# A change to a kernel

A Trainium2 kernel in raw Bass. Each change is traced through the code before it is run; then its result is given, and at the end why.

## The inputs

From the reference program:

~~~python
D_MODEL = 1024
BATCH = 1
SEQ = 512
DEPTH = 1
CHUNK = 64
Q_BLOCK = 128
MEM_TOKENS = 256
D_MIX = D_MODEL
RWKV_HEAD = 64
RWKV_WIDTH = D_MIX // 2
RWKV_HEADS = RWKV_WIDTH // RWKV_HEAD
DECAY_LORA = 64
AAA_LORA = 64
GATE_LORA = 128
RWKV_COLS = 3 * RWKV_WIDTH + DECAY_LORA + AAA_LORA + GATE_LORA
GN_EPS = 64e-5
DIFF_WIDTH = D_MIX - RWKV_WIDTH
DIFF_HEADS = 4
DIFF_VDIM = DIFF_WIDTH // DIFF_HEADS
DIFF_QKDIM = DIFF_VDIM // 2
DIFF_COLS = 3 * DIFF_WIDTH
D_IN_TOTAL = RWKV_COLS + DIFF_COLS
MEM_HEADS = 4
MEM_HEAD_DIM = D_MODEL // MEM_HEADS
D_FF = 4 * D_MODEL
RMS_EPS = 1e-5
NEG_INF = -1e30
DEPTH_2 = 2
HEAD_DIM = 128
EPS = 1e-6
N_HEADS_A = 4
A_WIDTH = N_HEADS_A * HEAD_DIM
IDX_HEADS = 8
IDX_DIM = 64
IDX_TOPK_MAX = 256
N_HEADS_B = 4
GLA_DK = 64
GLA_DV = 128
GLA_GATE_RANK = 16
GLA_TAU = 16.0
B_WIDTH = N_HEADS_B * GLA_DV
N_HEADS_C = 8
C_WIDTH = N_HEADS_C * HEAD_DIM
SB_QBLOCK = 128
ROPE_THETA = 500000.0
ROPE_FRACTION = 4
D_FF_2 = 4 * D_MODEL
def setup_inputs(seed=0):
    out = dict(first_inputs(seed))
    for name, value in second_inputs(seed + 1).items():
        if name != "x":
            out[name + "_2"] = value
    return out
def setup_inputs(seed=0):
    import zlib
    import numpy as np
    out = dict(_drawn_inputs(seed))
    spreads = {}
    factors = {'a0': 2.705,
     'k_k': 2.719,
     'lnx_b': 4.222,
     'norm_mem_w': 6.081,
     'norm_src_w': 4.614,
     'gq_a_2': 8.0,
     'gk_a_2': 8.0,
     'g_gla_2': 6.909,
     'gq_c_2': 8.0,
     'gk_c_2': 8.0}
    for name, (base, spread) in spreads.items():
        noise = np.random.default_rng([zlib.crc32(name.encode()), seed]).standard_normal(out[name].shape)
        drawn = base * np.exp(spread * noise) if base else spread * noise
        out[name] = __import__('jax').numpy.asarray(drawn.astype(out[name].dtype))
    for name, factor in factors.items():
        out[name] = (out[name] * factor).astype(out[name].dtype)
    return out
~~~

## The kernel

This version passes the check below. Parts that the changes do not touch are left out, as marked.

~~~python
from contextlib import ExitStack
import math
import numpy as np
import concourse.bass as bass
from concourse import mybir
F32 = mybir.dt.float32
F32R = mybir.dt.float32r
ACT = mybir.ActivationFunctionType
ALU = mybir.AluOpType
AX = mybir.AxisListType
LN_EXP = "natural_log_exp_and_others"
P = 128
S = 512
KT = 8
TT = S // P
# ... lines 16 to 18 left out
DEC = math.exp(-0.5)
# ... lines 20 to 63 left out
KK_SCALE = 65536.0
# ... lines 65 to 81 left out
        half = rot // 2
# ... lines 83 to 121 left out
        self.sems, self.own, self.n, self.latest = sems, own, {}, None
    def inc(self, name=None):
        name = name or self.own
        self.n[name] = self.n.get(name, 0) + 1
        self.latest = (self.sems[name], self.n[name])
        return self.sems[name], 1
def build(nc, x_d, mem_d, w_d, c_d, v_d, out_d):
    ctx = ExitStack()
    with ctx:
# ... lines 131 to 144 left out
        AR, AR_PARTS = sb_both("AR", [P, NA, S])
        C = sb("C", [P, N_CONST])
        V = sb("V", [P, N_VEC])
        SM = sb("SM", [P, 192])
        PB = [ctx.enter_context(nc.psum_tensor(f"PB{i}", [P, S], F32)) for i in range(8)]
        names = ["w_used", "w_round", "w_split", "x_hi", "x_lo", "vt_ev", "vt_tr", "hid_sq", "hid_hi", "half_h", "act_step",
# ... lines 151 to 160 stand in the diff
                 "gla_out", "g_ede", "ke_in", "ke_tr", "ke_ev", "kv2_mm", "sh_ev", "go_mm", "go_sq", "go_nm", "go_ln", "go_rs",
                 "go_ev", "c_sq", "c_nm", "c_rs", "c_sc", "c_rln", "c_abs", "c_exp", "c_l", "c_nl", "c_la", "c_prob"]
        sems = {n: ctx.enter_context(nc.semaphore(n)) for n in names}
        x_in = [ctx.enter_context(nc.semaphore(f"x_in{i}")) for i in range(KT // 2)]
        slot_loaded = [ctx.enter_context(nc.semaphore(f"slot_loaded{i}")) for i in range(RING)]
        def cst(name, a=0, b=None):
            o, n = CO[name]
            return C[:, o + a:o + (n if b is None else b)]
        def vec(name, a=0, b=None):
            o, n = VO[name]
            return V[:, o + a:o + (n if b is None else b)]
        def sc(name):
            return cst("scalars", SC[name], SC[name] + 1)
        flat = AR[:, :, :].rearrange("p a n -> p (a n)")
        PW = S + 1
# ... lines 176 to 186 stand in the diff
        MAH, MAL, RL = arr(0, 16), arr(16, 32), AR[:, 59:61, :]
        STEPS = {"diff": [(h, t) for h in range(4) for t in range(TT)],
# ... lines 189 to 203 left out
        LAMP, LAME, NLAM, SUBW, KA1 = SM[:, 0:2], SM[:, 2:4], SM[:, 4:5], SM[:, 5:6], SM[:, 6:10]
        ECH = SM[:, 16:48].rearrange("p (a c) -> p a c", c=8)
# ... lines 206 to 211 left out
        def tile(t):
            return slice(t * P, (t + 1) * P)
        def pk(a, n=1, w=None):
            return AR[:, a:a + n, :].rearrange("p a (h n) -> p (a h) n", n=w)
        AQ_, BQ_, TU_, X_, L_ = ((41, 43), (45, 47), (49, 21), 51, (52, 53))
# ... lines 217 to 224 stand in the diff
        MT, MN = mview[:, 0:8, :], mview[:, 8:16, :]
# ... lines 226 to 243 left out
        def x_lo(x, k):
            plane = 40 + k if x == "mo" else k if x == "oc" else 48 + k if x == "mlp1" else None
            return MNL[:, k, :] if x == "src" else HNR[:, k, :] if plane is None else arr(plane, plane + 1)[:, 0, :]
        IQ, IK, MISC = AR[:, 0:4, :], AR[:, 4, :], AR[:, 47, :]
        QA, KA, VA = AR[:, 6:10, :], AR[:, 10:14, :], AR[:, 14:18, :]
        GQ, GK, GV, OG = AR[:, 18:20, :], AR[:, 20:22, :], AR[:, 22:26, :], AR[:, 26:30, :]
        SCORE, RLU, T1 = AR[:, 30:34, :], AR[:, 35:37, :], AR[:, 37, :]
        WORK, EQ = AR[:, 35, :], AR[:, 36, :]
# ... lines 252 to 255 left out
        GE = [AR[:, 44:46, :], AR[:, 46:48, :]]
        GQE, GKE, ATT = AR[:, 48:50, :], AR[:, 50:52, :], AR[:, 52:56, :]
        GEB, GED = AR[:, 0:2, :], AR[:, 2:4, :]
        GKT = AR[:, 38:40, :].rearrange("p a (t n) -> p (a t) n", n=256)
# ... lines 260 to 267 left out
        VT = {"diff": 0, "mem": 4, "ab": 12, "c": 20}
        EV2 = 50
        EV3 = EV2 + 13
        QK_AT, V_AT = range(10, 26, 2), range(11, 26, 2)
# ... lines 272 to 277 stand in the diff
        def rope_plane(j):
# ... lines 279 to 315 left out
        def _(act):
# ... lines 317 to 322 left out
            def f(out, in_, func, **k):
                return act.activation(out, in_, func, **k)
# ... lines 325 to 343 left out
            def used(name, i):
                act.wait_ge(sems["w_used"], UNIT[name] + i + 1)
# ... lines 346 to 354 left out
            act.wait_ge(sems["lam_mm"], 1)
# ... lines 356 to 365 left out
                act.wait_ge(sems["prep_mm"], p + 1)
                f(SIG[:, p, :], PB[4 + p][:, :], ACT.Sigmoid, bias=vec("w0", p, p + 1)).then_inc(*A.inc("prep_act"))
            for p in range(4):
                act.wait_ge(sems["prep_mm"], 4 + p + 1)
                f(AG[:, p, :], PB[4 + p][:, :], ACT.Sigmoid, bias=vec("a0", p, p + 1)).then_inc(*A.inc("prep_act"))
            for p in range(4):
                act.wait_ge(sems["prep_mm"], 8 + p + 1)
                f(GT[:, p, :], PB[4 + p][:, :], ACT.Copy).then_inc(*A.inc("prep_act"))
            for m in range(4):
                used("diff_q", m)
# ... lines 376 to 402 stand in the diff
                if j >= 2:
                    act.wait_ge(sems["pv_mm"], b + j - 1)
                f(PT_of(name)[:, j % 2, 0:n * P], PB[bank][:, 0:n * P], ACT.Copy).then_inc(*A.inc("tr_ev"))
            steps = STEPS["diff"]
            for i in range(len(steps) + LAG + 1):
                if i < len(steps):
                    w = (steps[i][1] + 1) * P
                    act.wait_ge(sems["sc_max"], i + 1)
                    if i >= 3:
                        act.wait_ge(sems["tr_mm"], i - 2)
# ... lines 413 to 418 stand in the diff
                if 0 <= j < len(steps) and steps[j][1] == TT - 1:
                    h = steps[j][0]
                    act.wait_ge(sems["pv_mm"], j + 1)
                    f(HN[:, 4 + h, :], PB[2 + h % 2][:, :], ACT.Copy).then_inc(*A.inc("od_ev"))
# ... lines 423 to 446 left out
            act.wait_ge(sems["sc_mm"], len(STEPS["diff"]))
# ... lines 448 to 468 left out
                act.wait_ge(sems["p1_mm"], t + 1)
                f(P1, PB[6][:, :].rearrange("p (a n) -> p a n", n=P), ACT.Copy).then_inc(*A.inc("p1_ev"))
                level_ev(t, 4)
                act.wait_ge(sems["ta_mm"], t + 1)
# ... lines 473 to 475 left out
                act.wait_ge(sems["w1_mm"], t + 1)
# ... lines 477 to 509 left out
                    f(MV[:, :, tile(m)], PB[m % 4][:, 0:MEM].rearrange("p (t n) -> p t n", t=2), ACT.Copy).then_inc(*A.inc("vt_ev"))
                if m:
                    act.wait_ge(sems["vt_tr"], VT["mem"] + m)
# ... lines 513 to 523 left out
                    act.wait_ge(sems["sc_max"], b + i + 1)
# ... lines 525 to 584 left out
            for i in range(30):
                if i == 10:
                    token_rs(0)
                if i - 1 in V_AT:
                    n = V_AT.index(i - 1)
                    act.wait_ge(sems["vt_tr"], VT["ab"] + n + 1)
                    scaled_tokens(v_plane(n), 2)
                if i < 5 or i in V_AT:
# ... lines 593 to 598 stand in the diff
                if i == 7:
                    for p in range(2):
                        act.wait_ge(sems["gate_in"], p + 1)
                        f(GE[1][:, p, :], GE[0][:, p, :], ACT.Abs).then_inc(*A.inc())
                    act.wait_ge(*A.latest)
                    f(GE[1], GE[1], ACT.Exp, scale=-1.0).then_inc(*A.inc())
# ... lines 605 to 622 left out
                if i in LEVEL_AT and LEVEL_AT[i] < 7:
                    l = LEVEL_AT[i] + 1
                    act.wait_ge(sems["lv_d"], l)
                    f(GE[l % 2], GE[l % 2], ACT.Abs).then_inc(*A.inc())
                    act.wait_ge(*A.latest)
                    f(GE[l % 2], GE[l % 2], ACT.Exp, scale=-1.0 / 16).then_inc(*A.inc("lv_e"))
                if i == 12:
# ... lines 630 to 640 stand in the diff
                        f(GSQ[:, h, :], PB[4 + h][:, :], ACT.Square).then_inc(*A.inc("go_sq"))
            act.preload_act_table_set(LN_EXP)
            for h in range(4):
                act.wait_ge(sems["go_nm"], h + 1)
                f(GSQ[:, h, :], PB[2 + h % 2][:, :], ACT.Ln, scale=1.0 / P, bias=sc("eps2")).then_inc(*A.inc("go_ln"))
# ... lines 646 to 656 left out
                    act.wait_ge(sems["sc_max"], b + i + 1)
# ... lines 658 to 695 left out
                    act.wait_ge(sems["sc_mm"], b + i + 1)
# ... lines 697 to 719 left out
                    act.wait_ge(sems["vt_tr"], VT["c"] + r // 2)
# ... lines 721 to 747 left out
        def _(dve):
            D = Count(sems, "dve_step")
# ... lines 750 to 754 left out
            def tt(out, a, b, op):
                return dve.tensor_tensor(out, a, b, op)
            def stt(out, a, scalar, b, op0, op1):
                return dve.scalar_tensor_tensor(out, a, scalar, b, op0, op1)
            def ts(out, a, s1, s2, op0, op1=None):
                if op1 is None:
                    return dve.tensor_scalar(out, a, s1, None, op0)
                return dve.tensor_scalar(out, a, s1, s2, op0, op1)
# ... lines 763 to 837 left out
            dve.wait_ge(sems["lam_exp"], 1)
            tt(NLAM, LAME[:, 1:2], LAME[:, 0:1], ALU.subtract).then_inc(*D.inc())
            dve.wait_ge(*D.latest)
            ts(NLAM, NLAM, 0.2, None, ALU.subtract).then_inc(*D.inc())
# ... lines 842 to 850 stand in the diff
                shift(K0 + p)
            dve.wait_ge(*D.latest)
            for p in range(4):
# ... lines 854 to 892 stand in the diff
            for i in range(len(steps) + 2):
                if i < len(steps):
                    w = (steps[i][1] + 1) * P
                    dve.wait_ge(sems["sc_mm"], i + 1)
                    banks = [PB[4 + 2 * (i % 2)], PB[5 + 2 * (i % 2)]]
# ... lines 898 to 903 left out
                if 0 <= j < len(steps):
                    w = (steps[j][1] + 1) * P
                    p1, p2 = PR1[j % 3][:, 0:w], PR2[j % 3][:, 0:w]
                    dve.wait_ge(sems["sc_exp"], 2 * (j + 1))
                    dve.reciprocal(recip(j, 0, 2), psum_of(j, 0, 2)).then_inc(*D.inc())
                    dve.wait_ge(*D.latest)
                    ts(p2, p2, recip(j, 1), NLAM, ALU.mult, ALU.mult).then_inc(*D.inc())
                    dve.wait_ge(*D.latest)
                    stt(p1, p1, recip(j, 0), p2, ALU.mult, ALU.add).then_inc(*D.inc("prob"))
# ... lines 913 to 920 stand in the diff
                o = CO[name][0]
                return C[:, o:o + P].rearrange("p (k n) -> p k n", k=2).unsqueeze(2).to_broadcast([P, 2, 4, 64])
            eye8 = cst("eye64").unsqueeze(1).to_broadcast([P, 8, 64])
# ... lines 924 to 934 left out
            def first_inverse(t):
                dve.wait_ge(sems["tu_mm"], t + 1)
                dst = [AR[:, TU_[t % 2]:TU_[t % 2] + 2, 256 * q:256 * q + 256].rearrange("p k (e n) -> p k e n", n=64) for q in range(2)]
# ... lines 938 to 947 left out
            def correction(t, l):
                dve.wait_ge(sems["lv_x"], 5 * t + l + 1)
# ... lines 950 to 967 stand in the diff
            fade(0)
            decays(0)
            first_inverse(0)
            masked(0, "aq", AQ_[0], (3, 7), "m_strict")
            lower(0, 0)
            masked(0, "bq", BQ_[0], (1, 6), "m_strict")
            for t in range(TT):
                correction(t, 0)
                if t:
                    innovation(2 * t - 2)
# ... lines 978 to 1029 left out
                    dve.wait_ge(sems["sc_mm"], BASE["mem"] + i + 1)
# ... lines 1031 to 1080 left out
            def evict(i):
                dst, s_ = ((MISC, 1.0) if i == 5 else (GQ[:, i - 6, :], 0.125) if i < 8 else (GK[:, i - 8, :], 1.0) if i < 10 else
                           (rope_plane(5 + QK_AT.index(i)), 1.0) if i in QK_AT else (OG[:, i - 26, :], 1.0))
                dve.wait_ge(sems["w_used"], UNIT["i_q"] + i + 1)
                stt(dst, PB[i % 2][:, :], s_, RSAB, ALU.mult, ALU.mult).then_inc(*D.inc("ev_dve"))
# ... lines 1086 to 1140 left out
            def topk_round(t, n):
                w = (t + 1) * P
                src = SCORE[:, t, 0:w] if n == 0 else WORK[:, 0:w]
# ... lines 1144 to 1150 left out
            def topk_end(t):
# ... lines 1152 to 1161 left out
                ts(NGT, NGT, -1.0, 128.0, ALU.mult, ALU.add).then_inc(*D.inc())
                dve.wait_ge(*D.latest)
                stt(EQ[:, 0:w], WORK[:, 0:w], NGT, EQ[:, 0:w], ALU.is_le, ALU.mult).then_inc(*D.inc())
                dve.wait_ge(*D.latest)
                tt(s, s, EQ[:, 0:w], ALU.add).then_inc(*D.inc())
                dve.wait_ge(*D.latest)
# ... lines 1168 to 1190 stand in the diff
                        tt(GQE, GQ, GEB, ALU.mult).then_inc(*D.inc("ke_in"))
                    if l + 3 <= 8:
                        dve.wait_ge(sems["lv_in"], 2 * l + 2)
                        if l + 2 > 2:
                            rel(l + 2, GE[l % 2])
                if i - 1 in QK_AT:
                    a_scale(QK_AT.index(i - 1))
                if i - 2 in QK_AT:
# ... lines 1199 to 1205 stand in the diff
                bank, o = (6, 256 * t) if t < 2 else (7, 0)
                dve.wait_ge(sems["g_eb"], 1)
                if t == 0:
                    dve.tensor_copy(GSH[:, 1, :], PB[bank][:, o:o + 256]).then_inc(*D.inc("sh_ev"))
# ... lines 1210 to 1229 left out
                    dve.wait_ge(sems["sc_mm"], BASE["A"] + i + 1)
# ... lines 1231 to 1299 left out
        def _(pe):
# ... lines 1301 to 1310 left out
            def take(b):
                if free[b] is not None:
                    pe.wait_ge(sems[free[b][0]], free[b][1])
                    free[b] = None
            def mm(out, lhsT, rhs, start=True, stop=True, **k):
                return pe.matmul(out, lhsT, rhs, start=start, stop=stop, **k)
# ... lines 1317 to 1349 left out
            def project(n, bank0, ev, x, first=True, width=S, banks=4, evbase=0, norm=None):
                for m in range(n):
                    u = unit[0]
                    b = (bank0 + m) % banks
                    if first == "unit":
                        if m == 0:
                            first_unit(b, x, u, norm)
                        else:
                            take(b)
                            product(PB[b][:, :], weights(u, u), planes_of(x)).then_inc(*T.inc("w_used"))
                    elif first and m == 0:
                        first_pair((b, (b + 1) % banks), x, u, width)
                    elif not first or m > 1:
                        take(b)
                        product(PB[b][:, 0:width], weights(u, u), planes_of(x, 0, width)).then_inc(*T.inc("w_used"))
                    unit[0] += 1
                    free[b] = (ev, evbase + m + 1)
            def to_tokens(bank, src, n, ev, tiles=TT):
                pe.wait_ge(sems["vt_ev"], n + 1)
                take(bank)
                for t in range(tiles):
                    last = tr(PB[bank][:, tile(t)], src(t))
                last.then_inc(*T.inc("vt_tr"))
                free[bank] = ("ev_act", ev)
# ... lines 1374 to 1403 left out
            pe.wait_ge(sems["lam_in"], 1)
# ... lines 1405 to 1407 left out
            def prep(n, lhsT, rhs, w=S):
                b = 4 + n % 4
                take(b)
                mm(PB[b][:, :], lhsT, rhs).then_inc(*T.inc("prep_mm"))
                free[b] = ("prep_act", n + 1) if n < 12 else ("kkln_in", n - 11) if n < 16 else ("prep_dve", n - 15)
# ... lines 1413 to 1418 left out
            for p in range(4):
                prep(8 + p, vec("g_up", p * P, (p + 1) * P), PX[:, GD, 1:PW])
            project(4, 14, "ev_act", "mix", first=False, evbase=14)
# ... lines 1422 to 1437 stand in the diff
                    h, t = steps[i]
                    w = (t + 1) * P
                    if i == 0:
                        pe.wait_ge(sems["ev_act"], 22)
                    for m in range(2):
                        b = 4 + 2 * (i % 2) + m
                        take(b)
                        r = slice(64 * m, 64 * m + 64)
                        last = mm(PB[b][:, 0:w], DQ[r, h, tile(t)], DK[r, h, 0:w])
# ... lines 1447 to 1452 stand in the diff
                    take(0)
                    for k in range(steps[j][1] + 1):
                        last = tr(PB[0][:, tile(k)], PR1[j % 3][:, tile(k)])
                        if k == steps[j][1]:
                            last.then_inc(*T.inc("tr_mm"))
                    free[0] = ("tr_ev", j + 1)
# ... lines 1459 to 1469 stand in the diff
                        if k == t:
# ... lines 1471 to 1474 left out
            def px(m, t, lo=0, n=P):
                return PX[:, m, 1 + t * P + lo:1 + t * P + lo + n]
            def tokens(t, n, bank):
# ... lines 1478 to 1480 left out
                for p in range(4):
                    src = (alpha(p, t), px(V0 + p, t), BP[:, p, :], KP[:, p, :])[n]
# ... lines 1483 to 1485 left out
            def chunk_products(t, name, banks, ev, *kinds):
                take(banks[0])
                take(banks[1])
                for e in range(4):
                    for k, (lhs, rhs, swap) in enumerate(kinds):
                        for c in range(2):
                            half = 1 - c if swap else c
# ... lines 1493 to 1517 left out
                    pe.wait_ge(sems["lv_uev"], 5 * t + l)
# ... lines 1519 to 1544 left out
                pe.wait_ge(sems["lv_uev"], 5 * t + 5)
# ... lines 1546 to 1555 left out
            def solved_values(t):
                pe.wait_ge(sems["p1_ev"], t + 1)
# ... lines 1558 to 1564 left out
                last.then_inc(*T.inc("w1_mm"))
                free[2] = ("w1_ev", t + 1)
            def state_read(c):
                t, r = c // 2, slice(64 * (c % 2), 64 * (c % 2) + 64)
                pe.wait_ge(sems["ta_ev"], 2 * t + 2)
# ... lines 1570 to 1607 stand in the diff
                pe.wait_ge(sems["on_sq"], h + 1)
                b = 3 + h % 2
                take(b)
                mm(PB[b][:, :], cst("ones"), OSQ[h]).then_inc(*T.inc("on_mm"))
# ... lines 1612 to 1618 left out
            for t in range(TT):
# ... lines 1620 to 1634 left out
                widen(t, 1)
# ... lines 1636 to 1641 stand in the diff
                if t:
# ... lines 1643 to 1650 stand in the diff
                    tokens(t + 1, 2, 7)
# ... lines 1652 to 1660 left out
                    b_products(t + 1)
# ... lines 1662 to 1670 stand in the diff
            for p in range(4):
                mm(PB[p][:, :], cst("bd_ones"), HN[:, p, :]).then_inc(*T.inc("gn_mm"))
# ... lines 1673 to 1699 left out
                    pe.wait_ge(sems["ev_act"], evb + 16 + 2 * h + 2)
# ... lines 1701 to 1780 left out
                    pe.wait_ge(sems["ev_act"], EV2 + j + 1)
# ... lines 1782 to 1786 left out
            for i in range(30):
# ... lines 1788 to 1819 left out
                if i - 1 in QK_AT:
# ... lines 1821 to 1823 left out
                    mm(PB[2][:, :], cst("ones"), SQA[:, j % 2, :]).then_inc(*T.inc("a_mm"))
                    free[2] = ("a_rs", j + 1)
                if i in LEVEL_AT:
                    l = LEVEL_AT[i]
                    if l:
# ... lines 1829 to 1845 stand in the diff
                    n = V_AT.index(i - 1)
                    to_tokens(2, lambda t: v_plane(n)[:, tile(t)], VT["ab"] + n, EV2 + 6 + n)
# ... lines 1848 to 1858 left out
                    pe.wait_ge(sems["ev_act"], EV3)
# ... lines 1860 to 1862 left out
                        pe.wait_ge(sems["ke_ev"], t // 2 + 1)
# ... lines 1864 to 1870 left out
                if i == 28:
                    for h in range(4):
                        take(4 + h)
                        for t in range(TT):
                            th, e = t // 2, 2 * (t % 2) + h // 2
# ... lines 1876 to 1900 left out
                    mm(PB[b][:, 0:w], QA[:, h, tile(t)], KA[:, h, 0:w]).then_inc(*T.inc("sc_mm"))
# ... lines 1902 to 1950 left out
                        mm(PB[b][:, 0:w], CQ[:, h, tile(t)], CK[:, h, 0:w]).then_inc(*T.inc("sc_mm"))
# ... lines 1952 to 1958 left out
                        pe.wait_ge(sems["ev_act"], EV3 + h + 1)
# ... lines 1960 to 2012 left out
        for half in range(2):
# ... lines 2014 to 2032 left out
    mu = i["mu_shift"][0]
# ... lines 2034 to 2062 left out
~~~

## The check

Each version is built for the chip and then run in the instruction-level simulator with its race detector on. The run must end, and the outputs must be finite and agree with the reference within bounds. A version can fail by a data race, a semaphore race, a deadlock, NaN or inf, wrong values, a read of memory that it has not written, or a refusal by the build. The simulator fills memory that was never written with NaN and refuses most reads of bytes that still belong to an earlier tile. The race detector takes semaphore waits and drains, with what follows from them, as order. Queue order serves between TensorE's matmuls and transposes, except in the row-tile case below; on another engine it does not order a compute instruction's write after an earlier compute instruction's read, whatever the distance. It also counts as data races, when nothing orders them, two engines on one PSUM bank and 32-partition quadrant, reads included; two matmuls from different row tiles of one tiling mode into one bank and quadrant; and two Pool instructions in which different Q7 cores both read or both write the same 16 partitions, the cores being counted from each operand's start partition. A wait on an engine's compute instruction covers its earlier compute instructions. Most reads of SBUF or PSUM bytes last written under another tensor's name are refused, padding included.

## Change 1, to the kernel above

~~~diff
--- before.py
+++ after.py
@@ -151,10 +151,10 @@
                  "dve_step", "stage", "mem_in", "c_in", "c_rest", "v_in", "stored", "norm_h", "norm_sq", "norm_acc", "norm_ms",
                  "norm_rs", "norm_out", "sq_used", "fin_sq", "fin_used", "fin_rs1", "fin_ms2", "fin_rs2", "rs_ab", "rs_tok", "rs_tok_ev",
                  "ev_act", "ev_dve", "c_ev", "lora_in", "kk_sq", "bonus_in", "prep_mm", "prep_act", "prep_dve", "sig_ready",
-                 "kkln_in", "kk_rs", "cs_ready", "exp_ready", "exp_used", "lam_in", "lam_mm", "lam_exp", "sc_mm", "sc_max",
+                 "kkln_in", "kk_rs", "cs_ready", "exp_ready", "kk_mul", "lam_in", "lam_mm", "lam_exp", "sc_mm", "sc_max",
                  "sc_exp", "prob", "tr_mm", "tr_ev", "pv_mm", "o_ev", "od_ev", "on_sq", "on_mm", "on_ln", "on_rs", "on_out", "prep_end", "ch_in", "ch_tr",
                  "ch_trev", "tu_mm", "tu_in", "aq_mm", "aq_ev", "bq_mm", "bq_ev", "l_in", "lv_x", "lv_xev", "lv_tu", "lv_tev",
-                 "lv_uev", "p1_mm", "p1_ev", "ta_mm", "ta_ev", "w1_mm", "w1_ev", "g_ev", "sa_mm",
+                 "lv_uev", "p1_mm", "p1_ev", "ta_mm", "ta_ev", "w1_mm", "w1_ev", "g_ev", "sa_mm", "ys_mm",
                  "sa_ev", "gu_mm", "y_mm", "y_ev", "gn_mm", "gn_c", "gn_sq", "gn_ln", "gn_rs", "mix_out", "relu", "mlp_a",
                  "rope_mm", "rope_ev", "iw_tr", "iw_ev", "gate_mm", "gate_in", "gate_ln", "gb_ready", "idx_mm", "idx_r",
                  "idx_acc", "a_sq", "a_mm", "a_rs", "a_sc", "lv_d", "lv_e", "lv_in", "lvl_mm", "lvl_ev", "g_eb", "g_ed",
@@ -176,11 +176,13 @@
         PX = flat[:, 0:14 * PW].rearrange("p (m n) -> p m n", n=PW)
         LORA, GD, K0, R0, V0 = 0, 1, 2, 6, 10
         SIG, CS, AG, KK, BON, GT = (AR[:, a:a + 4, :] for a in (15, 19, 23, 27, 31, 35))
-        TMP = AR[:, 39:41, :]
+        TMP = [AR[:, a, :] for a in (39, 40, 61, 62)]
+        KS = AR[:, 49:53, :]
         DQ, DK, DV = (AR[:, a:a + 4, :] for a in (41, 45, 49))
         SQ, ACC, LN, RS = AR[:, 48:56, :], AR[:, 56, :], AR[:, 57, :], AR[:, 58, :]
         PT = AR[:, 57:59, :]
         PR1, PR2 = ([AR[:, a, :] for a in planes] for planes in ((53, 54, 59), (55, 56, 60)))
+        V_BANK = (2, 3, 1, 3)
         OSQ = [AR[:, a, :] for a in (43, 44, 47, 48)]
         def arr(a, b):
             return AR_PARTS[a // PART][:, a % PART:a % PART + b - a, :]
@@ -217,8 +219,8 @@
         TOKA, TOKB, TOKK, TOKV = ([pk(a, 1, 128) for a in ab] for ab in ((54, 63), (55, 56), (57, 58), (59, 60)))
         BP, KP = pk(61, 1, 128), pk(62, 1, 128)
         TA, W1, SA, P1 = pk(39, 1, 64), pk(40, 1, 128), pk(18, 1, 128), pk(20, 1, 128)
-        GS = [pk(a, 1, 128) for a in (15, 16, 17)]
-        TG = pk(19, 1, 128)
+        GS = [AR[:, a, 0:256].rearrange("p (a n) -> p a n", n=64) for a in (15, 16, 17)]
+        TG = AR[:, 19, 0:256].rearrange("p (a n) -> p a n", n=64)
         def sub(plane, half, n):
             return AR[64 * half:64 * half + 64, plane, 64 * n:64 * n + 64]
         mview = AR[:, 0:8, :].rearrange("p a (b m) -> p (a b) m", m=MEM)
@@ -272,6 +274,7 @@
         EVD = {i: n + 1 for n, i in enumerate([*range(5, 10), *QK_AT, *range(26, 30)])}
         LEVELS = [None, 1, 2, 4, 8, 16, 32, 64]
         LEVEL_AT = {11 + 2 * l: l for l in range(8)}
+        LEVEL_ORDER = (0, 2, 1, 3)
         INDEX_STEPS = [(t, h) for t in range(1, TT) for h in range(8)]
         def v_plane(n):
             return VA[:, n, :] if n < 4 else GV[:, n - 4, :]
@@ -376,27 +379,27 @@
                 f(DQ[:, m, :], PB[(14 + m) % 4][:, :], ACT.Copy, scale=0.125).then_inc(*A.inc("ev_act"))
             for p in range(4):
                 act.wait_ge(sems["kkln_in"], p + 1)
-                f(CS[:, p, :], CS[:, p, :], ACT.Ln).then_inc(*A.inc())
+                f(KS[:, p, :], KS[:, p, :], ACT.Ln).then_inc(*A.inc())
             act.wait_ge(*A.latest)
             for p in range(4):
-                f(CS[:, p, :], CS[:, p, :], ACT.Exp, scale=-0.5, bias=sc("kkb")).then_inc(*A.inc("kk_rs"))
+                f(KS[:, p, :], KS[:, p, :], ACT.Exp, scale=-0.5, bias=sc("kkb")).then_inc(*A.inc("kk_rs"))
             for m in range(4):
+                act.wait_ge(sems["cs_ready"], m + 1)
+                f(SIG[:, m, :], SIG[:, m, :], ACT.Exp, scale=-DEC).then_inc(*A.inc("exp_ready"))
+                f(TMP[m], CS[:, m, :], ACT.Exp, scale=DEC).then_inc(*A.inc("exp_ready"))
+                f(CS[:, m, :], CS[:, m, :], ACT.Exp, scale=-DEC).then_inc(*A.inc("exp_ready"))
                 used("diff_k", m)
                 f(DK[:, m, :], PB[(18 + m) % 4][:, :], ACT.Copy).then_inc(*A.inc("ev_act"))
-            for p in range(4):
-                act.wait_ge(sems["cs_ready"], p + 1)
-                f(SIG[:, p, :], SIG[:, p, :], ACT.Exp, scale=-DEC).then_inc(*A.inc("exp_ready"))
-                if p >= 2:
-                    act.wait_ge(sems["exp_used"], p - 1)
-                f(TMP[:, p % 2, :], CS[:, p, :], ACT.Exp, scale=DEC).then_inc(*A.inc("exp_ready"))
-                f(CS[:, p, :], CS[:, p, :], ACT.Exp, scale=-DEC).then_inc(*A.inc("exp_ready"))
-            for m in range(5):
-                if m < 4:
-                    used("diff_v", m)
-                    f(DV[:, m, :], PB[(22 + m) % 4][:, :], ACT.Copy).then_inc(*A.inc("vt_ev"))
-                if m:
-                    act.wait_ge(sems["vt_tr"], VT["diff"] + m)
-                    f(DV[:, m - 1, :], PB[4 + (m - 1) % 2][:, :], ACT.Copy).then_inc(*A.inc("ev_act"))
+            def value_ev(m):
+                used("diff_v", m)
+                f(DV[:, m, :], PB[V_BANK[m]][:, :], ACT.Copy).then_inc(*A.inc("vt_ev"))
+            def value_tokens_ev(m):
+                act.wait_ge(sems["vt_tr"], VT["diff"] + m + 1)
+                f(DV[:, m, :], PB[V_BANK[m]][:, :], ACT.Copy).then_inc(*A.inc("ev_act"))
+            act.wait_ge(sems["kk_mul"], 4)
+            value_ev(0)
+            value_ev(1)
+            value_tokens_ev(0)
             def tr_evac(name, j, n, bank=0):
                 b = BASE[name]
                 act.wait_ge(sems["tr_mm"], b + j + 1)
@@ -413,6 +416,10 @@
                     for m, pr in enumerate((PR1, PR2)):
                         f(pr[i % 3][:, 0:w], PB[4 + 2 * (i % 2) + m][:, 0:w], ACT.Exp, bias=nmax(i, m), accum_out=psum_of(i, m))\
                             .then_inc(*A.inc("sc_exp"))
+                if i < 2:
+                    value_ev(2 + i)
+                if i < 3:
+                    value_tokens_ev(1 + i)
                 if 3 <= i < len(steps) + 3:
                     tr_evac("diff", i - 3, steps[i - 3][1] + 1)
                 j = i - LAG
@@ -593,6 +600,11 @@
                     dst = IQ[:, i, :] if i < 4 else IK if i == 4 else v_plane(V_AT.index(i))
                     act.wait_ge(sems["w_used"], UNIT["i_q"] + i + 1)
                     f(dst, PB[i % 2][:, :], ACT.Copy).then_inc(*A.inc("ev_act" if i < 5 else "vt_ev"))
+                if i == 26:
+                    for n in range(2):
+                        act.wait_ge(sems["ke_tr"], n + 1)
+                        f(GKT[:, 2 * n:2 * n + 2, :], PB[4 + n][:, :].rearrange("p (t n) -> p t n", n=256), ACT.Copy)\
+                            .then_inc(*A.inc("ke_ev"))
                 if i >= 26:
                     act.wait_ge(sems["ev_dve"], EVD[i])
                     f(OG[:, i - 26, :], OG[:, i - 26, :], ACT.Silu).then_inc(*A.inc())
@@ -630,11 +642,6 @@
                     act.wait_ge(sems["g_ed"], 1)
                     f(GEB, GB, ACT.Exp, scale=1.0 / 16).then_inc(*A.inc("g_eb"))
                     f(GED, GED, ACT.Exp, scale=1.0 / 16).then_inc(*A.inc("g_ede"))
-                if i == 26:
-                    for n in range(2):
-                        act.wait_ge(sems["ke_tr"], n + 1)
-                        f(GKT[:, 2 * n:2 * n + 2, :], PB[4 + n][:, :].rearrange("p (t n) -> p t n", n=256), ACT.Copy)\
-                            .then_inc(*A.inc("ke_ev"))
                 if i == 28:
                     for h in range(4):
                         act.wait_ge(sems["go_mm"], h + 1)
@@ -842,9 +849,9 @@
             def shift(m, name=None):
                 dve.wait_ge(sems["ev_act"], m + 1)
                 cur = PX[:, m, 1:PW]
-                tt(TMP[:, m % 2, :], PX[:, m, 0:S], cur, ALU.subtract).then_inc(*D.inc())
+                tt(TMP[m % 2], PX[:, m, 0:S], cur, ALU.subtract).then_inc(*D.inc())
                 dve.wait_ge(*D.latest)
-                stt(cur, TMP[:, m % 2, :], vec("mu", m, m + 1), cur, ALU.mult, ALU.add).then_inc(*D.inc(name))
+                stt(cur, TMP[m % 2], vec("mu", m, m + 1), cur, ALU.mult, ALU.add).then_inc(*D.inc(name))
             shift(LORA, "lora_in")
             shift(GD, "lora_in")
             for p in range(4):
@@ -854,39 +861,39 @@
                 ts(KK[:, p, :], PX[:, K0 + p, 1:PW], vec("k_k", p, p + 1), None, ALU.mult).then_inc(*D.inc())
             dve.wait_ge(*D.latest)
             for p in range(4):
-                tt(CS[:, p, :], KK[:, p, :], KK[:, p, :], ALU.mult).then_inc(*D.inc("kk_sq"))
+                tt(KS[:, p, :], KK[:, p, :], KK[:, p, :], ALU.mult).then_inc(*D.inc("kk_sq"))
             for m in range(R0, 14):
                 shift(m)
             for p in range(4):
                 dve.wait_ge(sems["prep_act"], 4 + p + 1)
-                ts(TMP[:, p % 2, :], AG[:, p, :], vec("k_a", p, p + 1), KA1[:, p:p + 1], ALU.mult, ALU.add).then_inc(*D.inc())
+                ts(TMP[p % 2], AG[:, p, :], vec("k_a", p, p + 1), KA1[:, p:p + 1], ALU.mult, ALU.add).then_inc(*D.inc())
                 dve.wait_ge(*D.latest)
-                tt(PX[:, K0 + p, 1:PW], PX[:, K0 + p, 1:PW], TMP[:, p % 2, :], ALU.mult).then_inc(*D.inc())
+                tt(PX[:, K0 + p, 1:PW], PX[:, K0 + p, 1:PW], TMP[p % 2], ALU.mult).then_inc(*D.inc())
                 dve.wait_ge(*D.latest)
                 stt(BON[:, p, :], PX[:, R0 + p, 1:PW], vec("r_k", p, p + 1), PX[:, K0 + p, 1:PW], ALU.mult, ALU.mult)\
                     .then_inc(*D.inc("bonus_in"))
-            for p in range(4):
-                dve.wait_ge(sems["prep_mm"], 12 + p + 1)
-                ts(CS[:, p, :], PB[4 + p][:, :], 1e-24, KK_SCALE, ALU.max, ALU.mult).then_inc(*D.inc("kkln_in"))
-            for p in range(4):
-                dve.wait_ge(sems["kk_rs"], p + 1)
-                tt(KK[:, p, :], KK[:, p, :], CS[:, p, :], ALU.mult).then_inc(*D.inc())
-                dve.wait_ge(*D.latest)
-                tt(AG[:, p, :], AG[:, p, :], KK[:, p, :], ALU.mult).then_inc(*D.inc())
             dve.wait_ge(sems["c_rest"], 16)
             for p in range(4):
                 dve.tensor_tensor_scan(CS[:, p, :], cst("reset64"), SIG[:, p, :], 0.0, ALU.mult, ALU.add).then_inc(*D.inc())
                 dve.wait_ge(*D.latest)
                 tt(SIG[:, p, :], CS[:, p, :], SIG[:, p, :], ALU.subtract).then_inc(*D.inc("cs_ready"))
             for p in range(4):
+                dve.wait_ge(sems["prep_mm"], 12 + p + 1)
+                ts(KS[:, p, :], PB[4 + p][:, :], 1e-24, KK_SCALE, ALU.max, ALU.mult).then_inc(*D.inc("kkln_in"))
+            for p in range(4):
+                dve.wait_ge(sems["kk_rs"], p + 1)
+                tt(KK[:, p, :], KK[:, p, :], KS[:, p, :], ALU.mult).then_inc(*D.inc("kk_mul"))
+                dve.wait_ge(*D.latest)
+                tt(AG[:, p, :], AG[:, p, :], KK[:, p, :], ALU.mult).then_inc(*D.inc())
+            for p in range(4):
+                dve.wait_ge(sems["exp_ready"], 3 * p + 3)
+                tt(KK[:, p, :], KK[:, p, :], SIG[:, p, :], ALU.mult).then_inc(*D.inc())
+                tt(AG[:, p, :], AG[:, p, :], TMP[p], ALU.mult).then_inc(*D.inc())
+                tt(PX[:, K0 + p, 1:PW], PX[:, K0 + p, 1:PW], TMP[p], ALU.mult).then_inc(*D.inc())
+                tt(PX[:, R0 + p, 1:PW], PX[:, R0 + p, 1:PW], CS[:, p, :], ALU.mult).then_inc(*D.inc())
+            for p in range(4):
                 dve.wait_ge(sems["prep_mm"], 16 + p + 1)
                 tt(BON[:, p, :], PB[4 + p][:, :], PX[:, V0 + p, 1:PW], ALU.mult).then_inc(*D.inc("prep_dve"))
-            for p in range(4):
-                dve.wait_ge(sems["exp_ready"], 3 * p + 3)
-                tt(KK[:, p, :], KK[:, p, :], SIG[:, p, :], ALU.mult).then_inc(*D.inc())
-                tt(AG[:, p, :], AG[:, p, :], TMP[:, p % 2, :], ALU.mult).then_inc(*D.inc())
-                tt(PX[:, K0 + p, 1:PW], PX[:, K0 + p, 1:PW], TMP[:, p % 2, :], ALU.mult).then_inc(*D.inc("exp_used"))
-                tt(PX[:, R0 + p, 1:PW], PX[:, R0 + p, 1:PW], CS[:, p, :], ALU.mult).then_inc(*D.inc())
             dve.tensor_copy(ECH, CS[:, :, 63::64]).then_inc(*D.inc("prep_end"))
             dve.wait_ge(*D.latest)
             steps = STEPS["diff"]
@@ -913,8 +920,6 @@
             for g in GS:
                 dve.memset(g, 0.0).then_inc(*D.inc())
             dve.wait_ge(*D.latest)
-            def four(bank):
-                return PB[bank][:, :].rearrange("p (a n) -> p a n", n=P)
             def quads(x, n):
                 return x.rearrange("p (k e n) -> p k e n", k=n, n=64)
             def pair_mask(name):
@@ -950,18 +955,17 @@
                 tt(AR[:, X_, :].rearrange("p (a n) -> p a n", n=64), eye8, PB[0][:, :].rearrange("p (a n) -> p a n", n=64), ALU.subtract)\
                     .then_inc(*D.inc("lv_xev"))
             def fade(c):
-                tt(TG, GS[c % 3], ECH[:, :, c:c + 1].to_broadcast([P, 4, P]), ALU.mult).then_inc(*D.inc())
+                tt(TG, GS[c % 3], ECH[:, :, c:c + 1].to_broadcast([P, 4, 64]), ALU.mult).then_inc(*D.inc())
             def innovation(c):
                 r = slice(64 * (c % 2), 64 * (c % 2) + 64)
                 dve.wait_ge(sems["w1_ev"], c // 2 + 1)
                 dve.wait_ge(sems["sa_mm"], c + 1)
-                tt(SA[r], W1[r], four(3)[r], ALU.subtract).then_inc(*D.inc("sa_ev"))
+                for q in range(2):
+                    tt(SA[r, :, 64 * q:64 * q + 64], W1[r, :, 64 * q:64 * q + 64],
+                       PB[(3, 7)[q]][r, 0:256].rearrange("p (a n) -> p a n", n=64), ALU.subtract).then_inc(*D.inc("sa_ev"))
             def next_state(c):
                 dve.wait_ge(sems["gu_mm"], c + 1)
-                g1 = GS[(c + 1) % 3]
-                tt(g1[0:64, :, 0:64], TG[0:64, :, 0:64], four(4)[0:64, :, 0:64], ALU.add).then_inc(*D.inc())
-                tt(g1[64:128, :, 64:128], TG[64:128, :, 64:128], four(4)[64:128, :, 64:128], ALU.add)\
-                    .then_inc(*D.inc("g_ev"))
+                tt(GS[(c + 1) % 3], TG, PB[4][:, 0:256].rearrange("p (a n) -> p a n", n=64), ALU.add).then_inc(*D.inc("g_ev"))
                 dve.wait_ge(*D.latest)
                 fade(c + 1)
                 dve.wait_ge(*D.latest)
@@ -1168,23 +1172,30 @@
                 ts(s, s, -1.0, -NEG, ALU.add, ALU.mult).then_inc(*D.inc())
             rounds = [(t, n) for t in range(1, TT) for n in range(16)]
             for i in range(11, 27):
-                if i in QK_AT:
+                if i in QK_AT or i == 26:
                     evict(i)
                 if i in LEVEL_AT:
                     l = LEVEL_AT[i]
                     mask = cst("gla_mask", 7 * P, 8 * P) if l == 0 else cst("gla_mask", (l - 1) * P, l * P)
-                    for n in range(4):
-                        dve.wait_ge(sems["lvl_mm"], 4 * l + n + 1)
-                        dst, src = (x.rearrange("p (a n) -> p a n", n=P) for x in (ATT[:, n, :], PB[4 + n][:, :]))
+                    for x, n in enumerate(LEVEL_ORDER):
+                        dve.wait_ge(sems["lvl_mm"], 4 * l + x + 1)
                         if l == 0:
+                            dst, src = (v.rearrange("p (a n) -> p a n", n=P) for v in (ATT[:, n, :], PB[4 + n][:, :]))
                             tt(dst, src, mask.unsqueeze(1).to_broadcast([P, 4, P]), ALU.mult).then_inc(*D.inc("lvl_ev"))
                         else:
-                            dve.copy_predicated(dst, mask.bitcast(mybir.dt.uint32).unsqueeze(1).to_broadcast([P, 4, P]), src)\
+                            size = LEVELS[l]
+                            dst, src = (v.rearrange("p (a g h n) -> p a g h n", a=4, h=2, n=size)[:, :, :, 1, :]
+                                        for v in (ATT[:, n, :], PB[4 + n][:, :]))
+                            some = mask.bitcast(mybir.dt.uint32).rearrange("p (g h n) -> p g h n", h=2, n=size)[:, :, 1, :]
+                            dve.copy_predicated(dst, some.unsqueeze(1).to_broadcast([P, 4, 64 // size, size]), src)\
                                 .then_inc(*D.inc("lvl_ev"))
                     if l < 7:
                         dve.wait_ge(sems["lv_e"], l + 1)
-                        tt(GQE, GQ, GE[(l + 1) % 2], ALU.mult).then_inc(*D.inc("lv_in"))
-                        tt(GKE, GK, GE[(l + 1) % 2], ALU.mult).then_inc(*D.inc("lv_in"))
+                        for dst, src, half in ((GQE, GQ, 1), (GKE, GK, 0)):
+                            size = LEVELS[l + 1]
+                            d_, s_, e_ = (v if l == 0 else v.rearrange("p a (g h n) -> p (a g) h n", h=2, n=size)[:, :, half, :]
+                                          for v in (dst, src, GE[(l + 1) % 2]))
+                            tt(d_, s_, e_, ALU.mult).then_inc(*D.inc("lv_in"))
                     else:
                         dve.wait_ge(sems["g_ede"], 1)
                         tt(GKE, GK, GED, ALU.mult).then_inc(*D.inc("ke_in"))
@@ -1199,7 +1210,6 @@
                     rope(5 + QK_AT.index(i - 2))
                 for t, n in rounds[3 * (i - 11):3 * (i - 11) + 3]:
                     topk_round(t, n)
-            evict(26)
             evict(27)
             for t in range(3):
                 dve.wait_ge(sems["kv2_mm"], max(t + 1, 2))
@@ -1422,16 +1432,16 @@
             pe.wait_ge(sems["c_rest"], 16)
             for p in range(4):
                 pe.wait_ge(sems["kk_sq"], p + 1)
-                prep(12 + p, cst("bd_ones"), CS[:, p, :])
+                prep(12 + p, cst("bd_ones"), KS[:, p, :])
             project(4, 18, "ev_act", "mix", first=False, evbase=18)
             for p in range(4):
                 pe.wait_ge(sems["bonus_in"], p + 1)
                 prep(16 + p, cst("bd_ones"), BON[:, p, :])
-            for m in range(5):
-                if m < 4:
-                    project(1, 22 + m, "vt_ev", "mix", first=False, evbase=VT["diff"] + m)
-                if m:
-                    to_tokens(4 + (m - 1) % 2, lambda t: DV[:, m - 1, tile(t)], VT["diff"] + m - 1, 22 + m)
+            def value_unit(m):
+                project(1, V_BANK[m], "vt_ev", "mix", first=False, evbase=VT["diff"] + m, banks=8)
+            def value_tokens(m):
+                to_tokens(V_BANK[m], lambda t: DV[:, m, tile(t)], VT["diff"] + m, 22 + m + 1)
+            value_unit(0)
             steps = STEPS["diff"]
             for i in range(len(steps) + LAG):
                 if i < len(steps):
@@ -1447,6 +1457,10 @@
                         if m:
                             last.then_inc(*T.inc("sc_mm"))
                         free[b] = ("sc_exp", 2 * (i + 1))
+                if i < 3:
+                    value_unit(i + 1)
+                if i < 4:
+                    value_tokens(i)
                 if 3 <= i < len(steps) + 3:
                     j = i - 3
                     pe.wait_ge(sems["prob"], j + 1)
@@ -1459,11 +1473,10 @@
                 j = i - LAG
                 if 0 <= j < len(steps):
                     h, t = steps[j]
-                    if j == 0:
-                        pe.wait_ge(sems["ev_act"], 26)
                     pe.wait_ge(sems["tr_ev"], j + 1)
                     b = 2 + h % 2
                     if t == 0:
+                        pe.wait_ge(sems["ev_act"], 23 + h)
                         take(b)
                     for k in range(t + 1):
                         last = mm(PB[b][:, tile(t)], DV[:, h, tile(k)], PT[:, j % 2, tile(k)], start=k == 0, stop=k == t)
@@ -1570,38 +1583,52 @@
                 if c:
                     pe.wait_ge(sems["g_ev"], c)
                 take(3)
+                take(7)
                 for p in range(4):
-                    last = mm(PB[3][r, tile(p)], TA[:, 4 * (c % 2) + p, :], GS[c % 3][:, p, :])
+                    for q in range(2):
+                        v = slice(64 * q, 64 * q + 64)
+                        last = mm(PB[(3, 7)[q]][r, 64 * p:64 * p + 64], TA[v, 4 * (c % 2) + p, :], GS[c % 3][v, p, :])
                 last.then_inc(*T.inc("sa_mm"))
-                free[3] = ("sa_ev", c + 1)
+                free[3], free[7] = ("sa_ev", 2 * c + 1), ("sa_ev", 2 * c + 2)
                 if c < 7:
                     take(4)
                     pe.wait_ge(sems["ch_trev"], 4 * t + 4)
                     for p in range(4):
-                        mm(PB[4][:, tile(p)], TOKK[t % 2][r, p, :], TOKV[t % 2][r, p, :], start=p == 0, stop=False, skip_group_check=True)
+                        for q in range(2):
+                            v = slice(64 * q, 64 * q + 64)
+                            mm(PB[4][v, 64 * p:64 * p + 64], TOKK[t % 2][r, p, v], TOKV[t % 2][r, p, v], start=p == 0, stop=False,
+                               skip_group_check=True)
             def state_add(c):
                 t, r = c // 2, slice(64 * (c % 2), 64 * (c % 2) + 64)
-                pe.wait_ge(sems["sa_ev"], c + 1)
+                pe.wait_ge(sems["sa_ev"], 2 * c + 2)
                 for p in range(4):
-                    last = mm(PB[4][:, tile(p)], TOKB[t % 2][r, p, :], SA[r, p, :], start=False, stop=True, skip_group_check=True)
+                    for q in range(2):
+                        v = slice(64 * q, 64 * q + 64)
+                        last = mm(PB[4][v, 64 * p:64 * p + 64], TOKB[t % 2][r, p, v], SA[r, p, v], start=False, stop=True,
+                                  skip_group_check=True)
                 last.then_inc(*T.inc("gu_mm"))
                 free[4] = ("g_ev", c + 1)
-            def y_chunk(t):
-                pe.wait_ge(sems["sa_ev"], 2 * t + 2)
+            def y_state(t):
+                pe.wait_ge(sems["g_ev"], 2 * t + 1)
                 take(5)
                 take(6)
+                for p in range(4):
+                    for c in range(2):
+                        for q in range(2):
+                            v = slice(64 * q, 64 * q + 64)
+                            last = mm(PB[5 + c][v, 64 * p:64 * p + 64], GS[(2 * t + c) % 3][v, p, :], px(R0 + p, t, 64 * c, 64)[v],
+                                      start=p == 0, stop=False, skip_group_check=True)
+                last.then_inc(*T.inc("ys_mm"))
+            def y_chunk(t):
+                pe.wait_ge(sems["sa_ev"], 4 * t + 4)
+                pe.wait_ge(sems["ys_mm"], t + 1)
                 for e in range(4):
-                    for i, (x, plane) in enumerate(((SA, AQ_[t % 2]), (TOKV[t % 2], BQ_[t % 2]))):
+                    for x, plane in ((SA, AQ_[t % 2]), (TOKV[t % 2], BQ_[t % 2])):
                         for c in range(2):
                             for q in range(2):
                                 r, v = slice(64 * c, 64 * c + 64), slice(64 * q, 64 * q + 64)
-                                mm(PB[5 + c][v, 64 * e:64 * e + 64], x[r, e, v], sub(plane + q, c, 4 + e),
-                                   start=e == 0 and i == 0, stop=False, skip_group_check=True)
-            def y_state(t):
-                for p in range(4):
-                    for c in range(2):
-                        last = mm(PB[5 + c][:, 64 * p:64 * p + 64], GS[(2 * t + c) % 3][:, p, :], px(R0 + p, t, 64 * c, 64),
-                                  start=False, stop=True, skip_group_check=True)
+                                last = mm(PB[5 + c][v, 64 * e:64 * e + 64], x[r, e, v], sub(plane + q, c, 4 + e),
+                                          start=False, stop=True, skip_group_check=True)
                 last.then_inc(*T.inc("y_mm"))
                 free[5], free[6] = ("y_ev", 2 * t + 1), ("y_ev", 2 * t + 2)
             def diff_norm(h):
@@ -1636,6 +1663,8 @@
                 if t:
                     state_read(2 * t - 1)
                 corner(t, 2)
+                if t:
+                    y_state(t - 1)
                 if t < 3:
                     tokens(t + 1, 0, 7)
                 widen(t, 2)
@@ -1643,8 +1672,6 @@
                     state_add(2 * t - 1)
                     y_chunk(t - 1)
                 corner(t, 3)
-                if t:
-                    y_state(t - 1)
                 widen(t, 3)
                 if t < 3:
                     tokens(t + 1, 1, 3)
@@ -1662,9 +1689,9 @@
                 solved_values(t)
             state_read(6)
             state_add(6)
+            y_state(3)
             state_read(7)
             y_chunk(3)
-            y_state(3)
             pe.wait_ge(sems["y_ev"], 8)
             for b in range(4):
                 take(b)
@@ -1829,17 +1856,18 @@
                         pe.wait_ge(sems["lv_in"], 2 * l)
                     else:
                         pe.wait_ge(sems["ev_dve"], EVD[9])
-                    for n in range(4):
-                        q, th = n // 2, n % 2
-                        r = slice(64 * q, 64 * q + 64)
-                        take(4 + n)
+                    k_, q_ = (GK, GQ) if l == 0 else (GKE, GQE)
+                    for th in range(2):
+                        take(4 + th)
+                        take(6 + th)
                         for e in range(4):
                             t, p = 2 * th + e // 2, e % 2
-                            k_, q_ = (GK, GQ) if l == 0 else (GKE, GQE)
-                            last = mm(PB[4 + n][:, tile(e)], k_[r, p, tile(t)], q_[r, p, tile(t)])
-                            if e == 3:
-                                last.then_inc(*T.inc("lvl_mm"))
-                        free[4 + n] = ("lvl_ev", 4 * l + n + 1)
+                            for q in range(2):
+                                r = slice(64 * q, 64 * q + 64)
+                                last = mm(PB[4 + 2 * q + th][:, tile(e)], k_[r, p, tile(t)], q_[r, p, tile(t)])
+                                if e == 3:
+                                    last.then_inc(*T.inc("lvl_mm"))
+                        free[4 + th], free[6 + th] = ("lvl_ev", 4 * l + 2 * th + 1), ("lvl_ev", 4 * l + 2 * th + 2)
                 if i - 2 in QK_AT:
                     rope_mm(5 + QK_AT.index(i - 2))
                 if i - 1 in V_AT:
~~~

### Trace

1. The diff, hunk by hunk.
 - Names: `exp_used` goes, `kk_mul` and `ys_mm` come.
 - Planes: `TMP` becomes 39, 40, 61, 62. `KS` is 49..52 (the `DV` planes). `V_BANK` = (2,3,1,3).
 - `GS`/`TG` shrink to [P,4,64].
 - `LEVEL_ORDER` = (0,2,1,3).
 - ACT: Ln/Exp on `KS`, exponentials interleaved with diff_k evictions, value evictions moved into the step loop.
 - ACT: the `ke_ev` copy moves ahead of Silu at i == 26.
 - DVE: `TMP[...]` indexing, squares into `KS`, scans before the kk block, the exp products before the bonus products.
 - DVE: `fade`, `innovation` (two subtractions, banks 3 and 7) and `next_state` reshaped.
 - DVE: `evict(26)` moved, level masks and products halved.
 - PE: `KS` operand, value units in the loop, split state products, `y_state` before `y_chunk`, level matmuls reordered.

2. `KS` against `DV`. Does ACT overwrite `KS` while DVE still reads it? `act.wait_ge(sems["kk_mul"], 4)` stands before `value_ev(0)`, and the fourth `kk_mul` is the last read of `KS`. PE reads `KS` in prep 12+p, and the DVE overwrite waits `prep_mm` 12+p+1. Ln waits `kkln_in`, the Exp waits `A.latest`, the DVE read waits `kk_rs`. Ordered throughout.

3. `TMP` without `exp_used`. ACT writes `TMP[m]` after `cs_ready` m+1. DVE's last earlier reads of planes 39 and 40 precede those increments, and a wait on a later instruction covers them. Each of the four planes is written once in this loop, so no reuse remains. DVE reads after `exp_ready` 3p+3: 3, 6, 9, 12. Closed.

4. Value banks. `value_unit(0)` uses bank 2, unit 1 bank 3, unit 2 bank 1, unit 3 bank 3. At i=0 PE issues unit 1 and tokens 0; i=1, unit 2 and tokens 1; i=2, unit 3 (bank 3, `take` waits `ev_act` 24) and tokens 2; i=3, tokens 3. ACT handles token eviction 1 at its i=0, value 3 at i=1, token 3 at i=2. Could this cycle? PE's i=3 score takes a bank released by `sc_exp` 4, which ACT issues at i=1, before it waits for tokens 3. No cycle. PV for head h waits `ev_act` 23+h, matching the count 22+h+1.

5. State products. In `state_read`, bank 3 receives only row tile q=0 and bank 7 only q=1. The frees are `sa_ev` 2c+1 and 2c+2; for c=0 that is 1 and 2, for c=7 15 and 16, equal to two increments per `innovation`. `state_add` waits 2c+2 and `y_chunk` 4t+4. In bank 4 each product of chunk c reads rows r only, so one row tile per chunk, and `take(4)` waits `g_ev` c between chunks. Start at p==0 for each q clears that half's quadrants only, as the Trainium skill's PSUM page gives for a zero region.

6. `y_state` then `y_chunk`. `y_state` puts row tile q into bank 5+c, partitions v(q); `y_chunk` puts row tile c there. For q≠c these are different row tiles in one bank and quadrant. `pe.wait_ge(sems["ys_mm"], t + 1)` orders them. `y_state(t)` waits `g_ev` 2t+1, i.e. 1, 3, 5, 7, when both states 2t and 2t+1 exist. `GS[(c+1)%3]` is overwritten only after `gu_mm` c+1, which is issued after the relevant reads. What `widen` uses as banks is left out.

7. Levels. The `lvl_mm` increments come for n=0, 2, 1, 3, matching `LEVEL_ORDER`; frees 4l+1 and 4l+2, then 4l+3 and 4l+4, fit. The predicated copy touches columns h=1; `GQE` is refreshed there and `GKE` on half 0. Stale halves were written at l=0, so they are finite.

8. The DVE kk block. New lines, per p: `tt(KK[:, p, :], KK[:, p, :], KS[:, p, :], ...).then_inc(*D.inc("kk_mul"))`, `dve.wait_ge(*D.latest)`, `tt(AG[:, p, :], AG[:, p, :], KK[:, p, :], ...).then_inc(*D.inc())`. For p=0 the AG product is covered by p=1's wait on `kk_mul` 2, likewise p=1 and p=2. After p=3's AG product nothing in that loop waits.

9. Which wait covers the p=3 AG product? Before, the scan loop followed, and its `dve.wait_ge(*D.latest)` after the first scan covered it. The scan now stands earlier. What follows directly is the exp loop, whose only waits are `exp_ready` 3, 6, 9, 12. At p=3 it runs `tt(KK[:, 3, :], KK[:, 3, :], SIG...)`, writing what the unwaited product reads, then `tt(AG[:, 3, :], AG[:, 3, :], TMP[3]...)`, reading and writing what it wrote.

10. Does `exp_ready` 12 follow from that product indirectly? ACT issues it after `cs_ready` 4, `kkln_in` 4 and `used("diff_k", 2)`. `cs_ready` and `kkln_in` are incremented by DVE before the kk block. The diff_k units on PE wait for `ev_act` evictions and earlier `kk_sq`, none later than the product. ACT's `kk_mul` wait comes after all exponentials, and `kk_mul` 4 itself precedes the AG product. No path exists.

11. Is queue order enough? The check grants it on TensorE only, and denies a write after an earlier read on other engines at any distance: `KK[:, 3, :]` is exactly that. For the AG read after write, the Trainium skill's vector-engine page says the per-instruction DRAIN does not make it safe, though one intervening op removed the staleness on silicon. One doubt stays: ACT already reads `CS` into `TMP` and then rewrites `CS` with no printed wait, so the detector may be more lenient for some such pairs.

12. Weighing: the space, bank, count and row-tile questions in steps 2 to 7 close on the printed lines, apart from the hidden bank use of `widen`. The kk block loses the wait that ordered its last AG product before the exp loop, on every schedule. The forecast is a reported data race on DVE over `KK[:, 3, :]` and `AG[:, 3, :]`; values would probably be right otherwise.

Verdict before the run: it fails with a data race (chance of passing: 27 in 100).

### Result

The version failed with a data race.

~~~text
RaceCondition: Single-core race (core 0)
READ(AR) without proper synchronization with prior op WRITE(AR) which is DVE instruction #98, but this READ is only synchronized with DVE instructions through #97.
Prior Instruction I-4891 : DVE TensorTensor wait:S[kk_mul]>=4 out=[dt.float32@AR_set+13312:[[32768, 128], [1, 512]]] in=[dt.float32@AR_set+13312:[[32768, 128], [1, 512]], dt.float32@AR_set+15360:[[32768, 128], [1, 512]]] op=AluOpType.mult  update:S[dve_step]++1
Current Instruction I-4909 : DVE TensorTensor out=[dt.float32@AR_set+13312:[[32768, 128], [1, 512]]] in=[dt.float32@AR_set+13312:[[32768, 128], [1, 512]], dt.float32@AR_set+31744:[[32768, 128], [1, 512]]] op=AluOpType.mult  update:S[dve_step]++1
~~~

## Trying a fix

Steps 8 to 10 found this. I-4891, DVE #98, is the p=3 product into `AG[:, 3, :]` (13312 = 26·512, plane 26); I-4909 multiplies that plane by `TMP[3]` (31744, plane 62), ordered only through #97. A wait on `D.latest` is needed between the two loops.

~~~diff
--- before.py
+++ after.py
@@ -886,4 +886,5 @@
                 dve.wait_ge(*D.latest)
                 tt(AG[:, p, :], AG[:, p, :], KK[:, p, :], ALU.mult).then_inc(*D.inc())
+            dve.wait_ge(*D.latest)
             for p in range(4):
                 dve.wait_ge(sems["exp_ready"], 3 * p + 3)
~~~

After the loop `D.latest` names the `dve_step` count of the p=3 `AG` product, so the wait covers every product before the exp loop reads or rewrites `KK` and `AG`. No count changes, and the product depends on nothing later, so no cycle arises. The remaining risk is a later fault that this one hid: the left-out banks of `widen` between `y_state` and `y_chunk`, or the halved level products. The printed counts there agree, so a pass is likelier. Chance of passing: 77 in 100.

The patched version failed with a data race.

~~~text
RaceCondition: Single-core race (core 0)
WRITE(AR) without proper synchronization with prior op READ(AR_r48_53) which is PE instruction #608, but this WRITE is only synchronized with PE instructions through #604.
Prior Instruction I-8272 :  PE Matmult out=[dt.float32@PB1_set:[[512, 128], [1, 512]]] in=[dt.float32r@AR_r48_53_set+2560:[[8192, 128], [1, 512]], dt.float32r@WL_set:[[2048, 128], [1, 128]]] start_tensor_calc=False stop_tensor_calc=False tile_size=(128, 128) tile_position=(0, 0) 
Current Instruction I-2521 : ACT Activation wait:S[sc_max]>=1 out=[dt.float32@AR_set+27136:[[32768, 128], [1, 128]], dt.float32@SM_set+56:[[192, 128], [1, 1]]] in=[dt.float32@PB4_set:[[512, 128], [1, 128]], dt.float32@SM_set+48:[[192, 128], [1, 1]], 1, 0] func=ActivationFunctionType.Exp  update:S[sc_exp]++1
~~~

### A second try, on top of the first

The first fault is gone; one that it hid shows. I-2521 is the first score exponential on ACT, writing `PR1[0]`: 27136 = 53·512, plane 53. I-8272 on PE reads the same plane (2560 = 5·512, past 48) for a product into `PB1`. `V_BANK[2]` is 1, so it is `value_unit(2)`; likely the left-out "mix" operand spans the `PR1`/`PR2` planes. At the wait `sc_max` 1 ACT is ordered only through PE #604, while the read is #608: the change issues units 1 to 3 inside the step loop, and of the value units ACT has waited for none past diff_v 1. Unit 3 has the same exposure. All units must precede the first exponential. Unit 3 cannot share bank 3 untransposed, so it takes bank 0, free until the first `tr`; the token transposes can stay in the loop.

~~~diff
--- before.py
+++ after.py
@@ -183,5 +183,5 @@
         PT = AR[:, 57:59, :]
         PR1, PR2 = ([AR[:, a, :] for a in planes] for planes in ((53, 54, 59), (55, 56, 60)))
-        V_BANK = (2, 3, 1, 3)
+        V_BANK = (2, 3, 1, 0)
         OSQ = [AR[:, a, :] for a in (43, 44, 47, 48)]
         def arr(a, b):
@@ -398,6 +398,6 @@
                 f(DV[:, m, :], PB[V_BANK[m]][:, :], ACT.Copy).then_inc(*A.inc("ev_act"))
             act.wait_ge(sems["kk_mul"], 4)
-            value_ev(0)
-            value_ev(1)
+            for m in range(4):
+                value_ev(m)
             value_tokens_ev(0)
             def tr_evac(name, j, n, bank=0):
@@ -417,6 +417,4 @@
                         f(pr[i % 3][:, 0:w], PB[4 + 2 * (i % 2) + m][:, 0:w], ACT.Exp, bias=nmax(i, m), accum_out=psum_of(i, m))\
                             .then_inc(*A.inc("sc_exp"))
-                if i < 2:
-                    value_ev(2 + i)
                 if i < 3:
                     value_tokens_ev(1 + i)
@@ -1443,5 +1441,6 @@
             def value_tokens(m):
                 to_tokens(V_BANK[m], lambda t: DV[:, m, tile(t)], VT["diff"] + m, 22 + m + 1)
-            value_unit(0)
+            for m in range(4):
+                value_unit(m)
             steps = STEPS["diff"]
             for i in range(len(steps) + LAG):
@@ -1459,6 +1458,4 @@
                             last.then_inc(*T.inc("sc_mm"))
                         free[b] = ("sc_exp", 2 * (i + 1))
-                if i < 3:
-                    value_unit(i + 1)
                 if i < 4:
                     value_tokens(i)
~~~

`value_ev(3)` waits for the last diff_v product, so every exponential and `PT` write follows all value-unit reads. Banks 2, 3, 1, 0 are released by `ev_act` 19 to 22. The first `tr` in bank 0 waits `ev_act` 26, which ACT gives at i=2; PE's i=3 scores need only `sc_exp` 4, from i=1, so no cycle. `vt_ev` and `ev_act` counts stay. Untested later parts, the state products beside `widen` and the levels, could still hide a fault. Chance of passing: 72 in 100.

The patched version passed the check.

The run confirms both repairs together; no hunk of the second patch was tested alone, and the patched version was not run on a chip. The patch cures both faults. It gives up issuing value units 1 to 3 inside the step loop. "All units must precede" holds only while `PR1`, `PR2` and `PT` keep their planes; moving them is another place to mend. The extent of the "mix" operand was a labelled guess at left-out lines. The second try's sentence that unit 3 "cannot share bank 3 untransposed" is false: `take(3)` would wait for `vt_ev` 2, by which ACT has copied unit 1 into `DV`, and the transposes of unit 1 would wait for `vt_ev` 4. Moving unit 3 to bank 0 is a choice and no part of the cure.

## Why change 1 failed

Two rules decide the runs. By the check and the first message, DVE queue order does not cover a read after a write. Before the change, the `dve.wait_ge(*D.latest)` inside the scan loop, which followed the AG products, supplied that order.

The second rule is the race detector's too: a write on one engine needs a wait that covers another engine's earlier read. Before the change, ACT ran all four `used("diff_v", m)` waits ahead of the step loop. They covered the operand reads of every value unit before the first score exponential.

On a chip, the Trainium skill's vector-engine page says DRAIN does not make a same-engine read-after-write safe, but that one intervening DVE op removed the staleness measured. Here 13 ops intervene (12 for p=0 to 2, plus the KK product at p=3), so harm is unlikely; not run.

The trace in hindsight. Steps 8 to 10 decided the first fault. Step 12's claim that the questions in steps 2 to 7 "close on the printed lines, apart from the hidden bank use of `widen`" is false: step 4 followed the banks and waits of the delayed value units but not their operand planes, and the second race lay there. Step 12 also forecast a race "over `KK[:, 3, :]` and `AG[:, 3, :]`"; the access that the message reports is the one to AG only. The KK write is issued just before I-4909 and was not reported, so step 11's "`KK[:, 3, :]` is exactly that" remains unconfirmed; the patched version's first added wait orders that pair too. Step 11's ACT doubt is settled for the detector only: the `CS` read and rewrite stay in the patched version, which passed. Step 6 left the banks of `widen` open because its lines are left out; the pass shows no reported conflict there.

To carry over. When a block moves away from behind another on VectorE, find which of its waits covered the last write of the block before, and check that a wait on that write, or on a later instruction that covers it, still stands before the new follower touches the same bytes. When matmuls move later, check also who overwrites the planes they read, not only their banks.
